# Splitting the first convolution's weight units: moved from GpSimd alone to ScalarE (high part) and VectorE (low part) inside the convolution loop

A Trainium2 kernel in raw Bass, reviewed for correctness before it was run.

## The reference

~~~python
import math
import jax, jax.numpy as jnp
from jax import lax
import numpy as np
D_MODEL = 1024
BATCH = 1
SEQ = 1024
DEPTH = 2
DEC_BATCH = 8
DEC_SEQ = 4
PAST_LEN = 256
PAGE_SIZE = 128
N_A_LAYERS = DEPTH // 2
N_B_LAYERS = DEPTH - N_A_LAYERS
N_HEADS = 16
HEAD_DIM = D_MODEL // N_HEADS
CONV_WIDTH = 31
D_FF = 256 * math.ceil(8 * D_MODEL / (3 * 256))
Q_BLOCK = 128
LOGIT_BIAS_INIT = -6.0
RMS_EPS = 1e-6
LN_EPS = 1e-5
kernel_name = 'yoco_conformer_conv_stick_breaking_step'
def rms_norm(x, g):
    xf = x.astype(jnp.float32)
    y = xf * lax.rsqrt(jnp.mean(xf * xf, axis=-1, keepdims=True) + RMS_EPS)
    return (y * g.astype(jnp.float32)).astype(x.dtype)
def layer_norm(x, g, b):
    xf = x.astype(jnp.float32)
    mu = jnp.mean(xf, axis=-1, keepdims=True)
    xc = xf - mu
    y = xc * lax.rsqrt(jnp.mean(xc * xc, axis=-1, keepdims=True) + LN_EPS)
    return (y * g.astype(jnp.float32) + b.astype(jnp.float32)).astype(x.dtype)
def swiglu(h, w_gate, w_up, w_down):
    return (jax.nn.silu(h @ w_gate) * (h @ w_up)) @ w_down
def conformer_conv(h, buf, w_pw1, b_pw1, w_dw, b_dw, ln_g, ln_b, w_pw2, b_pw2):
    a = h @ w_pw1 + b_pw1
    d = a.shape[-1] // 2
    u = a[..., :d] * jax.nn.sigmoid(a[..., d:])
    full = jnp.concatenate([buf.astype(u.dtype), u], axis=1)
    new_buf = full[:, full.shape[1] - (CONV_WIDTH - 1):]
    c = lax.conv_general_dilated(
        full, w_dw[:, None, :].astype(u.dtype), window_strides=(1,), padding='VALID',
        dimension_numbers=('NWC', 'WIO', 'NWC'), feature_group_count=d) + b_dw
    c = jax.nn.silu(layer_norm(c, ln_g, ln_b))
    return c @ w_pw2 + b_pw2, new_buf
def stick_breaking_weights(z, mask):
    log_beta = jax.nn.log_sigmoid(z)
    log_1m = jnp.where(mask, jax.nn.log_sigmoid(-z), 0.0)
    ax = z.ndim - 1
    tail = lax.cumsum(log_1m, axis=ax, reverse=True) - log_1m
    return jnp.where(mask, jnp.exp(log_beta + tail), 0.0)
def stick_breaking_prompt(q, k, v, bias):
    b, t, h, dh = q.shape
    nb = t // Q_BLOCK
    scale = 1.0 / math.sqrt(dh)
    q_blocks = q.reshape(b, nb, Q_BLOCK, h, dh).transpose(1, 0, 2, 3, 4)
    kpos = jnp.arange(t)
    bias_f = bias.astype(jnp.float32)[None, :, None, None]
    def block(args):
        q_blk, start = args
        z = jnp.einsum('bqhd,bkhd->bhqk', q_blk, k,
                       preferred_element_type=jnp.float32) * scale + bias_f
        qpos = start + jnp.arange(Q_BLOCK)
        mask = kpos[None, :] < qpos[:, None]
        a = stick_breaking_weights(z, mask)
        return jnp.einsum('bhqk,bkhd->bqhd', a, v.astype(jnp.float32)).astype(q.dtype)
    out = lax.map(block, (q_blocks, jnp.arange(nb) * Q_BLOCK))
    return out.transpose(1, 0, 2, 3, 4).reshape(b, t, h, dh)
def stick_breaking_sample(q, k_new, v_new, k_past, v_past, bias):
    p = k_past.shape[1]
    tn = q.shape[1]
    scale = 1.0 / math.sqrt(q.shape[-1])
    z = jnp.concatenate([
        jnp.einsum('bqhd,bkhd->bhqk', q, k_past, preferred_element_type=jnp.float32),
        jnp.einsum('bqhd,bkhd->bhqk', q, k_new, preferred_element_type=jnp.float32)],
        axis=-1) * scale + bias.astype(jnp.float32)[None, :, None, None]
    kpos = jnp.arange(p + tn)
    qpos = p + jnp.arange(tn)
    mask = kpos[None, :] < qpos[:, None]
    a = stick_breaking_weights(z, mask)
    out = (jnp.einsum('bhqk,bkhd->bqhd', a[..., :p], v_past.astype(jnp.float32))
           + jnp.einsum('bhqk,bkhd->bqhd', a[..., p:], v_new.astype(jnp.float32)))
    return out.astype(q.dtype)
def setup_inputs(seed: int = 0) -> dict:
    key = jax.random.key(seed)
    ks = jax.random.split(key, 32)
    f32 = jnp.float32
    n_pages = PAST_LEN // PAGE_SIZE
    n_used = DEC_BATCH * n_pages
    n_phys = n_used + max(1, n_used // 4)
    hd = N_HEADS * HEAD_DIM
    def nrm(k, shape, scale=1.0):
        return jax.random.normal(k, shape, f32) * scale
    page_table = jax.random.permutation(ks[5], n_phys)[:n_used].reshape(DEC_BATCH, n_pages).astype(jnp.int32)
    return {
        'x_prompt': nrm(ks[0], (BATCH, SEQ, D_MODEL)),
        'x_sample': nrm(ks[1], (DEC_BATCH, DEC_SEQ, D_MODEL)),
        'state_conv': nrm(ks[2], (N_A_LAYERS, DEC_BATCH, CONV_WIDTH - 1, D_MODEL), 0.5),
        'cache_k': nrm(ks[3], (n_phys, PAGE_SIZE, N_HEADS, HEAD_DIM)),
        'cache_v': nrm(ks[4], (n_phys, PAGE_SIZE, N_HEADS, HEAD_DIM)),
        'page_table': page_table,
        'norm_mix': 1.0 + nrm(ks[6], (DEPTH, D_MODEL), 0.02),
        'norm_ffn': 1.0 + nrm(ks[7], (DEPTH, D_MODEL), 0.02),
        'conv_w_pw1': nrm(ks[8], (N_A_LAYERS, D_MODEL, 2 * D_MODEL), D_MODEL ** -0.5),
        'conv_b_pw1': nrm(ks[9], (N_A_LAYERS, 2 * D_MODEL), 0.02),
        'conv_w_dw': nrm(ks[10], (N_A_LAYERS, CONV_WIDTH, D_MODEL), CONV_WIDTH ** -0.5),
        'conv_b_dw': nrm(ks[11], (N_A_LAYERS, D_MODEL), 0.02),
        'conv_ln_g': 1.0 + nrm(ks[12], (N_A_LAYERS, D_MODEL), 0.02),
        'conv_ln_b': nrm(ks[13], (N_A_LAYERS, D_MODEL), 0.02),
        'conv_w_pw2': nrm(ks[14], (N_A_LAYERS, D_MODEL, D_MODEL), D_MODEL ** -0.5),
        'conv_b_pw2': nrm(ks[15], (N_A_LAYERS, D_MODEL), 0.02),
        'kv_norm': 1.0 + nrm(ks[16], (D_MODEL,), 0.02),
        'w_kv': nrm(ks[17], (D_MODEL, 2 * hd), D_MODEL ** -0.5),
        'w_q': nrm(ks[18], (N_B_LAYERS, D_MODEL, hd), 0.5 * D_MODEL ** -0.5),
        'w_o': nrm(ks[19], (N_B_LAYERS, hd, D_MODEL), hd ** -0.5),
        'b_logit': LOGIT_BIAS_INIT + nrm(ks[24], (N_B_LAYERS, N_HEADS), 0.5),
        'ffn_w_gate': nrm(ks[20], (DEPTH, D_MODEL, D_FF), D_MODEL ** -0.5),
        'ffn_w_up': nrm(ks[21], (DEPTH, D_MODEL, D_FF), D_MODEL ** -0.5),
        'ffn_w_down': nrm(ks[22], (DEPTH, D_FF, D_MODEL), D_FF ** -0.5),
        'final_norm': 1.0 + nrm(ks[23], (D_MODEL,), 0.02),
    }
def reference(x_prompt, x_sample, state_conv, cache_k, cache_v, page_table,
              norm_mix, norm_ffn, conv_w_pw1, conv_b_pw1, conv_w_dw, conv_b_dw,
              conv_ln_g, conv_ln_b, conv_w_pw2, conv_b_pw2, kv_norm, w_kv, w_q, w_o,
              b_logit, ffn_w_gate, ffn_w_up, ffn_w_down, final_norm):
    xp, xs = x_prompt, x_sample
    dec_b, n_pages = page_table.shape
    hd = N_HEADS * HEAD_DIM
    k_past = cache_k[page_table].reshape(dec_b, n_pages * PAGE_SIZE, N_HEADS, HEAD_DIM)
    v_past = cache_v[page_table].reshape(dec_b, n_pages * PAGE_SIZE, N_HEADS, HEAD_DIM)
    def shared_kv(x):
        kv = rms_norm(x, kv_norm) @ w_kv
        b, t = x.shape[0], x.shape[1]
        return (kv[..., :hd].reshape(b, t, N_HEADS, HEAD_DIM),
                kv[..., hd:].reshape(b, t, N_HEADS, HEAD_DIM))
    conv_bufs_p, conv_bufs_s = [], []
    k_p = v_p = k_s = v_s = None
    for l in range(DEPTH):
        if l < N_A_LAYERS:
            prm = (conv_w_pw1[l], conv_b_pw1[l], conv_w_dw[l], conv_b_dw[l],
                   conv_ln_g[l], conv_ln_b[l], conv_w_pw2[l], conv_b_pw2[l])
            zero_buf = jnp.zeros((xp.shape[0], CONV_WIDTH - 1, xp.shape[-1]), xp.dtype)
            hp, bp = conformer_conv(rms_norm(xp, norm_mix[l]), zero_buf, *prm)
            hs, bs = conformer_conv(rms_norm(xs, norm_mix[l]), state_conv[l], *prm)
            conv_bufs_p.append(bp)
            conv_bufs_s.append(bs)
        else:
            if l == N_A_LAYERS:
                k_p, v_p = shared_kv(xp)
                k_s, v_s = shared_kv(xs)
            j = l - N_A_LAYERS
            qp = (rms_norm(xp, norm_mix[l]) @ w_q[j]).reshape(xp.shape[0], xp.shape[1], N_HEADS, HEAD_DIM)
            qs = (rms_norm(xs, norm_mix[l]) @ w_q[j]).reshape(xs.shape[0], xs.shape[1], N_HEADS, HEAD_DIM)
            op = stick_breaking_prompt(qp, k_p, v_p, b_logit[j])
            os_ = stick_breaking_sample(qs, k_s, v_s, k_past, v_past, b_logit[j])
            hp = op.reshape(xp.shape[0], xp.shape[1], hd) @ w_o[j]
            hs = os_.reshape(xs.shape[0], xs.shape[1], hd) @ w_o[j]
        xp = xp + hp
        xs = xs + hs
        xp = xp + swiglu(rms_norm(xp, norm_ffn[l]), ffn_w_gate[l], ffn_w_up[l], ffn_w_down[l])
        xs = xs + swiglu(rms_norm(xs, norm_ffn[l]), ffn_w_gate[l], ffn_w_up[l], ffn_w_down[l])
    y_prompt = rms_norm(xp, final_norm)
    y_sample = rms_norm(xs, final_norm)
    state_conv_prompt = jnp.stack(conv_bufs_p, axis=0)
    state_conv_sample = jnp.stack(conv_bufs_s, axis=0)
    return (y_prompt, y_sample, state_conv_prompt, state_conv_sample, k_p, v_p, k_s, v_s)
_drawn_inputs = setup_inputs
def setup_inputs(seed=0):
    import zlib
    import numpy as np
    out = dict(_drawn_inputs(seed))
    spreads = {}
    factors = {'cache_k': 3.433,
     'norm_ffn': 3.001,
     'conv_ln_g': 3.802,
     'conv_ln_b': 4.125,
     'kv_norm': 8.21,
     'w_q': 2.948,
     'final_norm': 8.446,
     'conv_b_pw2': 4.222}
    for name, (base, spread) in spreads.items():
        noise = np.random.default_rng([zlib.crc32(name.encode()), seed]).standard_normal(out[name].shape)
        drawn = base * np.exp(spread * noise) if base else spread * noise
        out[name] = __import__('jax').numpy.asarray(drawn.astype(out[name].dtype))
    for name, factor in factors.items():
        out[name] = (out[name] * factor).astype(out[name].dtype)
    return out
~~~

## The kernel before

This version passed the check below.

Parts that the change does not touch are left out, as marked.

~~~python
from contextlib import ExitStack
import numpy as np
import concourse.bass as bass
from concourse import mybir
F32 = mybir.dt.float32
F32R = mybir.dt.float32r
I32 = mybir.dt.int32
ALU = mybir.AluOpType
ACT = mybir.ActivationFunctionType
ds = bass.ds
P = 128
D = 1024
KC = D // P
SEQ = 1024
NB, NQ = 8, 4
NS = NB * NQ
T = SEQ + NS
NTG = 3
TG = T // NTG
PT2 = SEQ - 2 * TG
FC = 2816 // P
NG = FC // 2
H, DH = 16, 64
W = 31
PAD = W - 1
PE_TAPS = 7
LATE_PE_TAPS = (8, 16)
LOOP_CHUNKS = KC - 2
CONV_OPS = 2 * (W - PE_TAPS)
# ... lines 30 to 34 left out
SLOT = PAD + NQ
RMS_EPS, LN_EPS = 1e-6, 1e-5
RAW, RING = 2, 4
QT = 512
CLIP = 30.0
MASKED = -1e30
DEC_SPLIT = 6
NZ = 4
LEAD = 5
AT_TILES = 3
LN_EXP_SET = 6
PARAMS = [("g_mix0", 8), ("g_ffn0", 8), ("g_kv", 8), ("g_mix1", 8), ("g_ffn1", 8), ("g_final", 8),
          ("b_pw1", 16), ("b_dw", 8), ("ln_g", 8), ("ln_b", 8), ("b_pw2", 8), ("w_dw", 8 * W)]
NPAR = sum(n for _, n in PARAMS)
# ... lines 49 to 51 left out
U_K = U_FFN0 + 3 * FC
U_V = U_K + 8
U_Q = U_V + 8
U_O = U_Q + 8
U_O2 = U_O + 8
U_FFN1 = U_O2 + 8
UNITS = U_FFN1 + 3 * FC
UNITS_CONV = U_PW2
UNITS_ATT = U_O + 2
assert UNITS % 4 == 0 and UNITS_CONV % 4 == 0 and UNITS_ATT % 4 == 0 and U_FFN1 % 4 == 2
HEAD_CHUNKS = (
    ((3, 0, 4),), ((0, 0, 1), (2, 0, 3)), ((5, 2, 4),), ((1, 0, 2), (5, 0, 2)), ((4, 1, 4),), ((6, 3, 4),),
    ((4, 0, 1), (6, 0, 3)), ((7, 4, 4),), ((7, 0, 4),))
NCHUNK = len(HEAD_CHUNKS)
NATT = H * NCHUNK
PAIR = 2 * NCHUNK
REST_TILE = {3: 0, 5: 1, 1: 2, 4: 0, 6: 1, 7: 2}
SMALL_REST = {0: 0, 2: P + 1}
REST_FREE = {0: -2, 1: -7, 2: -2, 3: 0, 4: 1, 5: 4, 7: 4}
OUT_CHUNK = {NCHUNK + 3: 0, PAIR - 1: 1}
# ... lines 72 to 89 left out
PAIR_FIRST, FOUR_FIRST = layer_jobs(2), layer_jobs(4)
PAIR_LAST = [(u, tg) for u in range(KC - 2) for tg in range(NTG)] + \
            [(u, tg) for tg in range(NTG) for u in (KC - 2, KC - 1)]
OUT_JOBS = [(u, tg) for u in range(KC) for tg in range(2)] + [(u, 2) for u in range(KC)]
DEC_SCORES = {j: range(2 * j - 2, 2 * j) for j in range(1, 9)}
DEC_VALUES = {j: range(4 * (j - 12), 4 * (j - 12) + 4) for j in range(12, 16)}
DEC_CUM = 11
GROUP_JOBS = [(cc, tg) for cc in range(2) for tg in range(NTG)]
FIRST_GROUP_JOBS = [(cc, tg) for tg in range(NTG) for cc in range(2)]
# ... lines 99 to 106 left out
PASSED = [None]
def build(nc, x_t, params, wstream, conv_state, cache_kt, cache_v, page_table, bias_row, bias_dec,
          y_t, u_tail, us_tail, k_t, v_nat, k_scr, q_scr):
    ctx = ExitStack()
    def sem(name):
        return ctx.enter_context(nc.semaphore(name))
    def sb(name, shape, dt=F32, stack=None):
        return (stack or ctx).enter_context(nc.sbuf_tensor(name, shape, dt))
# ... lines 115 to 117 left out
    xl = sb("xl", [P, KC, T], F32R)
    w_raw = sb("w_raw", [P, RAW, KC * P])
    wh = sb("wh", [P, RING, KC * P], F32R)
    wl = sb("wl", [P, RING, KC * P], F32R)
    par = sb("par", [P, NPAR])
    eps = sb("eps", [P, 2])
# ... lines 124 to 183 left out
    banks = [ctx.enter_context(nc.psum_tensor(f"bank{i}", [P, 512], F32)) for i in range(8)]
    A, B, DN = banks[0:3], banks[3:6], banks[6:8]
    Z, TB = banks[0:NZ], banks[NZ:6]
# ... lines 187 to 195 left out
    def tgs(tg):
        return slice(tg * TG, (tg + 1) * TG)
    w_in = [sem(f"w_in{i}") for i in range(RAW)]
    w_hi = sem("w_hi")
    w_split = sem("w_split")
    w_done = sem("w_done")
    x_in = [sem(f"x_in{tg}") for tg in range(NTG)]
    par_in = sem("par_in")
# ... lines 204 to 222 left out
    class Glu:
# ... lines 224 to 228 left out
        init = sem("conv_init")
        conv = sem("conv_step")
        saved = [sem("conv_saved0"), sem("conv_saved1")]
        dec_saved = sem("conv_dec_saved")
# ... lines 233 to 310 left out
    def _(sp):
        def load_unit(u):
            wait_alone(sp, w_split, u + 1)
            sp.dma_start(w_raw[:, u % RAW], wstream[u]).then_inc(w_in[u % RAW], 16)
        def load_units(first, last):
            with sp.Fori(0, (last - first) // 4) as it:
                for s in range(4):
                    u = it * 4 + (first + s)
                    wait_alone(sp, w_split, u + 1)
                    sp.dma_start(w_raw[:, (first + s) % RAW], wstream[ds(u, 1)].rearrange("a p n -> (a p) n"))\
                      .then_inc(w_in[(first + s) % RAW], 16)
        load_units(0, UNITS_ATT)
        for n in range(2):
# ... lines 324 to 326 left out
        def load_head(it, e):
# ... lines 328 to 330 left out
            for part in range(2):
                for half in range(2):
                    sp.dma_start(q_sb[e][part][DH * half:DH * half + DH, :].bitcast(F32), q_scr[h, part])\
                      .then_inc(Att.q_in[e], 16)
            wait_count(sp, Att.av, used)
# ... lines 336 to 365 left out
        for n in range(4):
            load_values(n)
        unit = UNITS_ATT + 2
        for j, (u, tg) in enumerate(OUT_JOBS):
            if tg != 1 and unit < min(U_O + u + 5 + (8 if tg == 2 else 0), U_FFN1 + 2):
                load_unit(unit)
                unit += 1
            for n in DEC_SCORES.get(j, ()):
                if n + 4 < 2 * NB:
                    load_keys(n + 4)
            for n in DEC_VALUES.get(j, ()):
                if n + 4 < 2 * NB:
                    load_values(n + 4)
        while unit < U_FFN1 + 2:
            load_unit(unit)
            unit += 1
        load_units(U_FFN1 + 2, UNITS)
    @block.gpsimd
    def _(pool):
        pool.sem_inc(w_split, RAW)
        pool.memset(eps[:, 0:1], RMS_EPS).then_inc(consts, 1)
        pool.memset(eps[:, 1:2], LN_EPS).then_inc(consts, 1)
        pool.memset(mean_w[:], 1.0 / D).then_inc(consts, 1)
        pool.memset(neg_one[:], -1.0).then_inc(consts, 1)
        pool.memset(ident[:], 0.0).then_inc(const_steps, 1)
        pool.memset(neg_tri[:], -1.0).then_inc(const_steps, 1)
        pool.wait_ge(const_steps, 2)
        pool.affine_select(out=ident[:], in_=ident[:], compare_op=ALU.not_equal, fill=1.0, base=0,
                           pattern=[[-1, P]], channel_multiplier=1).then_inc(consts, 1)
        pool.affine_select(out=neg_tri[:], in_=neg_tri[:], compare_op=ALU.is_ge, fill=0.0, base=0,
                           pattern=[[-1, P]], channel_multiplier=1).then_inc(consts, 1)
        pool.memset(ub[:, 0:PAD], 0.0).then_inc(consts, 1)
        def split_unit(u):
            wait_alone(pool, w_in[u % RAW], (u // RAW + 1) * 16)
            wait_alone(pool, w_done, u + 2)
            pool.tensor_copy(wh[:, u % RING], w_raw[:, u % RAW]).then_inc(w_hi, 1)
            pool.wait_ge(w_hi, u + 1)
            pool.tensor_tensor(wl[:, u % RING], w_raw[:, u % RAW], wh[:, u % RING].bitcast(F32), ALU.subtract)\
                .then_inc(w_split, 1)
        def split_units(first, last):
            with pool.Fori(0, (last - first) // 4) as it:
                for s in range(4):
                    u = it * 4 + (first + s)
                    q, r = divmod(first + s, RAW)
                    pool.wait_ge(w_in[r], (it * (4 // RAW) + (q + 1)) * 16)
                    wait_alone(pool, w_done, u + 2)
                    slot = (first + s) % RING
                    pool.tensor_copy(wh[:, slot], w_raw[:, r]).then_inc(w_hi, 1)
                    pool.wait_ge(w_hi, u + 1)
                    pool.tensor_tensor(wl[:, slot], w_raw[:, r], wh[:, slot].bitcast(F32), ALU.subtract)\
                        .then_inc(w_split, 1)
        split_units(0, UNITS_CONV)
        pool.wait_ge(us_in, 16)
        w_all = par[:, off["w_dw"]:off["w_dw"] + KC * W].rearrange("p (c k) -> p c k", k=W)
        taps = q_dec[:].rearrange("p c b q -> p (c b q)").rearrange("p (n c b q) -> p n c b q", n=2, c=KC, b=NB)
        def decode_conv(part, chunks):
            count = part * 2 * W
            shape = [P, chunks.stop - chunks.start, NB, NQ]
            acc = cv[:, chunks, SEQ:T].rearrange("p c (b q) -> p c b q", q=NQ)
            def per_chunk(cols):
                return cols.unsqueeze(2).unsqueeze(3).to_broadcast(shape)
            bias = per_chunk(par[:, off["b_dw"] + chunks.start:off["b_dw"] + chunks.stop])
            pool.wait_ge(Glu.out, 3 + NTG * chunks.stop)
            for k in range(W):
                tap = taps[:, k % 2, chunks]
                if k >= 2:
                    pool.wait_ge(Glu.dec, count + 2 * k - 2)
                pool.tensor_tensor(tap, us[:, chunks, :, k:k + NQ], per_chunk(w_all[:, chunks, k]), ALU.mult)\
                    .then_inc(Glu.dec, 1)
                pool.wait_ge(Glu.dec, count + 2 * k + 1)
                pool.tensor_tensor(acc, tap, bias if k == 0 else acc, ALU.add).then_inc(Glu.dec, 1)
        decode_conv(0, slice(0, DEC_SPLIT))
        decode_conv(1, slice(DEC_SPLIT, KC))
        pool.wait_ge(Glu.dec, 4 * W)
        pool.memset(q_dec[:], 0.0).then_inc(q_zero, 1)
        split_units(UNITS_CONV, UNITS_ATT)
        pool.wait_ge(n_kv.ready, NTG * KC)
        pool.memset(mask_src, MASKED).then_inc(Att.mask_src, 1)
        pool.wait_ge(Att.mask_src, 1)
        pool.affine_select(out=mask_src, in_=mask_src, compare_op=ALU.is_ge, fill=0.0, base=0,
                           pattern=[[1, P]], channel_multiplier=-1).then_inc(Att.mask_src, 1)
        for n in range(2):
            pool.wait_ge(k_stored[n], 5 * 16 * (KC // 2))
        for n in range(6):
            pool.wait_ge(v_stored[n], 16 * (3 * KC // 6))
        pool.memset(v_sb[:, :, DH:2 * DH], 0.0).then_inc(Att.v_zero, 1)
        def att_weights(g):
            pool.wait_ge(Att.sig, g + 1)
# ... lines 454 to 479 left out
        for u in range(U_O + 7, U_FFN1 + 2):
            split_unit(u)
        split_units(U_FFN1 + 2, UNITS)
    @block.scalar
    def _(act):
# ... lines 485 to 487 left out
        for tg in range(NTG):
            act.dma_start(x[:, :, tgs(tg)], x_t[:, tgs(tg)].rearrange("(c p) t -> p c t", p=P)).then_inc(x_in[tg], 16)
        act.dma_start(par[:], params).then_inc(par_in, 16)
        act.dma_start(us[:], conv_state).then_inc(us_in, 16)
        act.sem_inc(Glu.saved[0], 16)
        act.sem_inc(Glu.saved[1], 16)
        act.sem_inc(Ffn.hi, 2)
        def square(n, j, tile):
            act.wait_ge(n.ssq, j + 1)
            act.activation(sq[:, j % 2], tile, ACT.Square).then_inc(n.sq, 1)
        def inv_rms(n, tg, bank):
            if tg:
                act.wait_ge(n.rstd, tg)
            act.wait_ge(n.ms, tg + 1)
            act.activation(lnv[:], bank[:, 0:TG], ACT.Ln, bias=eps[:, 0:1]).then_inc(n.ln, 1)
            act.wait_ge(n.ln, tg + 1)
            act.activation(rstd[:, tgs(tg)], lnv[:], ACT.Exp, scale=-0.5).then_inc(n.rstd, 1)
        def split_norm(n, tg):
            for c in range(KC):
                j = tg * KC + c
                act.wait_ge(n.xg, j + 1)
                act.activation(xh[:, c, tgs(tg)], xg[:, j % 3], ACT.Copy).then_inc(n.hi, 1)
        def norm(n, bank_of):
            table(LN_EXP_SET)
            for tg in range(NTG):
                inv_rms(n, tg, bank_of(tg))
                split_norm(n, tg)
        act.wait_ge(consts, 7)
        act.activation(ident_r[:], ident[:], ACT.Copy).then_inc(consts, 1)
        for tg in range(NTG):
            act.wait_ge(x_in[tg], 16)
            for c in range(KC):
                square(n_mix0, tg * KC + c, x[:, c, tgs(tg)])
        norm(n_mix0, lambda tg: A[tg])
        act.wait_ge(par_in, 16)
        act.wait_ge(n_mix0.ready, NTG * KC)
        def conv_chunk(it, u):
            c = it * 2 + u
            taps = pe_taps(c)
            wait_alone(act, Glu.taps, c + 1)
            for k in range(taps):
                mm = act.activation(diag(k), ident[:], ACT.Copy, scale=pcol("w_dw", c * W + (W - taps + k)))
            mm.then_inc(Glu.diag, 1)
            for tg in range(NTG):
                j = it * (2 * NTG) + (u * NTG + tg)
                act.wait_ge(Glu.done, j + 1)
                wait_alone(act, Glu.out, j + 3)
                act.activation(sq[:, tg % 2], B[tg][:, 0:TG], ACT.Sigmoid, bias=pcol("b_pw1", c + KC))\
                   .then_inc(Glu.sig, 1)
            wait_alone(act, Glu.out, it * (2 * NTG) + (u * NTG + 3 + NTG))
            act.dma_start(u_tail[ds(c, 1)].rearrange("a p n -> (a p) n"), ubs[u][:, SEQ:SEQ + PAD])\
               .then_inc(Glu.saved[u], 16)
            wait_alone(act, Glu.taps, c + 2)
            for h in range(2):
                ins = act.activation(cv[:, ds(c, 1), h * QT:(h + 1) * QT].rearrange("p a t -> p (a t)"), DN[h][:],
                                     ACT.Identity, bias=pcol("b_dw", c))
            ins.then_inc(Glu.init, 1)
        with act.Fori(0, LOOP_CHUNKS // 2) as it:
            conv_chunk(it, 0)
            conv_chunk(it, 1)
        conv_chunk(LOOP_CHUNKS // 2, 0)
        conv_chunk(LOOP_CHUNKS // 2, 1)
        act.dma_start(us_tail, us[:]).then_inc(Glu.dec_saved, 16)
        def ln_squares(tg):
            for c in range(KC):
                j = tg * KC + c
                act.wait_ge(Glu.cen, j + 1)
                act.wait_ge(Glu.sqr, j + 1)
                act.activation(sq[:, j % 2], cv[:, c, tgs(tg)], ACT.Square).then_inc(Glu.sq, 1)
        def ln_tail(tg):
            table(LN_EXP_SET)
            act.wait_ge(Glu.sqr, 2 + (tg + 1) * KC)
            if tg:
                act.wait_ge(Glu.rstd, tg)
            act.activation(lnv[:], DN[tg % 2][:, 0:TG], ACT.Ln, bias=eps[:, 1:2]).then_inc(Glu.ln, 1)
            act.wait_ge(Glu.ln, tg + 1)
            act.activation(rstd[:, tgs(tg)], lnv[:], ACT.Exp, scale=-0.5).then_inc(Glu.rstd, 1)
            for c in range(KC):
                j = tg * KC + c
                act.wait_ge(Glu.y, j + 1)
                if j >= 3:
                    act.wait_ge(Glu.ready, j - 2)
                act.activation(xg[:, j % 3], cv[:, c, tgs(tg)], ACT.Silu, bias=pcol("ln_b", c),
                               scale=pcol("ln_g", c)).then_inc(Glu.act, 1)
                act.wait_ge(Glu.act, j + 1)
                act.activation(xh[:, c, tgs(tg)], xg[:, j % 3], ACT.Copy).then_inc(Glu.hi, 1)
        ln_squares(0)
        ln_squares(1)
        ln_tail(0)
        ln_squares(2)
        ln_tail(1)
        ln_tail(2)
        def residual_squares(l, n):
            for j, (u, tg) in enumerate(FOUR_FIRST):
                act.wait_ge(l.out, l.base + j + 7)
                square(n, j, x[:, u, tgs(tg)])
        residual_squares(l_pw2, n_ffn0)
        norm(n_ffn0, lambda tg: DN[tg % 2])
        def ffn(f, n_next):
            def tile(it, jj, cc, parity, tg):
# ... lines 588 to 591 left out
                act.wait_ge(f.mul, j + 4)
                act.activation(hh[:, 2 * parity + cc, tgs(tg)], B[jj % 3][:, 0:TG], ACT.Copy).then_inc(f.hi, 1)
            def group(it, parity, jobs=GROUP_JOBS):
                for jj, (cc, tg) in enumerate(jobs):
# ... lines 596 to 612 left out
        def project_out(l, out, scr, stored, scale):
# ... lines 614 to 624 left out
            for j, (c, tg) in enumerate(PAIR_FIRST):
                if c >= 2 and tg == 0:
                    act.wait_ge(stored[c % 2], per_chunk * (c // 2))
                    if out is None:
                        act.wait_ge(q_bd, 2 * (c - 1))
                n = TG if tg < NTG - 1 else PT2
                act.wait_ge(l.done, l.base + j + 1)
                act.activation(stage[:, c % 2, tgs(tg)], banks[j % 6][:, 0:TG], ACT.Copy, scale=scale)
                act.activation(stage_h[:, c % 2, tg * TG:tg * TG + n], banks[j % 6][:, 0:n], ACT.Copy, scale=scale)\
                   .then_inc(l.out, 1)
                if c and tg == NTG - 1:
                    store(c - 1)
            store(KC - 1)
# ... lines 638 to 648 left out
        for j, (c, tg) in enumerate(PAIR_LAST):
            if tg == 0 and c < 2:
                act.wait_ge(k_stored[c], 5 * 16 * (KC // 2))
            elif tg == 0:
                act.wait_ge(v_turn, 3 * (c - 1))
            act.wait_ge(l_v.done, l_v.base + j + 1)
            act.activation(stage[:, c % 2, tgs(tg)], banks[j % 6][:, 0:TG], ACT.Copy).then_inc(l_v.out, 1)
            if tg == NTG - 1 and 0 < c < KC - 1:
                store_values(c - 1)
        for tg in range(NTG):
# ... lines 659 to 670 left out
        def att_evict(g):
            act.wait_ge(Att.turn, g + 1)
            wait_count(act, Att.av, g + 1 - AT_TILES)
            act.activation(at_sb[:, g % AT_TILES], TB[g % 2][:], ACT.Copy).then_inc(Att.at[0], 1)
        def att_out(g):
            it, qt = g // PAIR, OUT_CHUNK[g % PAIR]
            act.wait_ge(Att.av, g + 1)
            act.activation(xh[:, it, qt * QT:(qt + 1) * QT], DN[qt][:], ACT.Copy).then_inc(Att.o_hi, 1)
        act.wait_ge(Att.const, 2)
        for slot in range(-LEAD, NATT):
            if 0 <= slot + 1 < NATT and (slot + 1) % 2 == 0:
                att_evict(slot + 1)
            if slot + LEAD < NATT:
                att_sigmoids(slot + LEAD)
            if slot >= 0 and slot % PAIR in OUT_CHUNK:
                att_out(slot)
        table(LN_EXP_SET)
        def dec_softplus():
# ... lines 689 to 697 left out
        def dec_out():
            act.wait_ge(Dec.pv, 4 + 2 * NB + KC)
            for e in range(2):
                rows = slice(DH * e, DH * e + DH)
                act.activation(xh[rows, :, SEQ:T].rearrange("p c (b q) -> p c b q", q=NQ),
                               DN[0][rows, :].rearrange("p (c b e q) -> p c b e q", c=KC, b=NB, e=2)[:, :, :, e],
                               ACT.Copy).then_inc(Dec.o_hi, 1)
        for j, (u, tg) in enumerate(OUT_JOBS):
            act.wait_ge(l_o.out, l_o.base + j + 7)
# ... lines 707 to 728 left out
    def _(v):
        v.sem_inc(Glu.out, 3)
        v.sem_inc(Glu.conv, 2 * CONV_OPS)
        v.sem_inc(Lin.out, 6)
        v.sem_inc(v_copy, 2)
# ... lines 734 to 742 left out
        def normalise(n, g_name, tg):
            if n.rstd is not None:
                v.wait_ge(n.rstd, tg + 1)
            for c in range(KC + 1):
# ... lines 747 to 749 left out
                        v.wait_ge(n.ready, j - 2)
                    v.scalar_tensor_tensor(out=xg[:, j % 3], in0=x[:, c, tgs(tg)], scalar=pcol(g_name, c),
                                           in1=rstd[:, tgs(tg)], op0=ALU.mult, op1=ALU.mult).then_inc(n.xg, 1)
                if c:
                    v.wait_ge(n.hi, j)
                    v.tensor_tensor(xl[:, c - 1, tgs(tg)], xg[:, (j - 1) % 3],
                                    xh[:, c - 1, tgs(tg)].bitcast(F32), ALU.subtract).then_inc(n.ready, 1)
        clear_ssq(n_mix0)
        for tg in range(NTG):
            for c in range(KC):
                add_square(n_mix0, tg, tg * KC + c)
        v.wait_ge(par_in, 16)
        for tg in range(NTG):
            normalise(n_mix0, "g_mix0", tg)
        v.wait_ge(us_in, 16)
        v.wait_ge(consts, 7)
        v.memset(ssq[:, 0:PAD], 0.0).then_inc(ub_pad, 1)
        v.wait_ge(ub_pad, 1)
        def glu_rows(half, u):
            c = half * 2 + u
            for tg in range(NTG):
                v.wait_ge(Glu.sig, c * NTG + (tg + 1))
                if tg == 0:
                    v.wait_ge(Glu.saved[u], half * 16 + 16)
                    v.wait_ge(Glu.conv, c * CONV_OPS + CONV_OPS)
                n = TG if tg < NTG - 1 else PT2
                ins = v.scalar_tensor_tensor(out=ubs[u][:, PAD + tg * TG:PAD + tg * TG + n], in0=A[tg][:, 0:n],
                                             scalar=pcol("b_pw1", c), in1=sq[:, tg % 2, 0:n],
                                             op0=ALU.add, op1=ALU.mult)
                if tg == NTG - 1:
                    row = us[:, c, :, PAD:SLOT] if isinstance(c, int) else \
                        us[:, ds(c, 1), :, PAD:SLOT].rearrange("p a b q -> p (a b) q")
                    ins = v.scalar_tensor_tensor(
                        out=row, in0=A[tg][:, PT2:TG].rearrange("p (b q) -> p b q", q=NQ), scalar=pcol("b_pw1", c),
                        in1=sq[:, tg % 2, PT2:TG].rearrange("p (b q) -> p b q", q=NQ), op0=ALU.add, op1=ALU.mult)
                ins.then_inc(Glu.out, 1)
        def conv(half, u):
            c = half * 2 + u
            v.wait_ge(Glu.init, c + 1)
            done = conv_ops_before(c) + 2 * CONV_OPS
            for k in range(W - pe_taps(c)):
                tap = par[:, off["w_dw"] + c * W + k:off["w_dw"] + c * W + k + 1] if isinstance(c, int) else \
                    par[:, ds(c * W + (off["w_dw"] + k), 1)]
                for h in range(2):
                    out = cv[:, c, h * QT:(h + 1) * QT] if isinstance(c, int) else \
                        cv[:, ds(c, 1), h * QT:(h + 1) * QT].rearrange("p a t -> p (a t)")
                    if k:
                        v.wait_ge(Glu.conv, done + (2 * k + h - 1))
                    v.scalar_tensor_tensor(out=out, in0=ubs[u][:, h * QT + k:h * QT + k + QT], scalar=tap, in1=out,
                                           op0=ALU.mult, op1=ALU.add).then_inc(Glu.conv, 1)
        glu_rows(0, 0)
        with v.Fori(0, KC // 2 - 1) as it:
            glu_rows(it, 1)
            conv(it, 0)
            glu_rows(it + 1, 0)
            conv(it, 1)
        glu_rows(KC // 2 - 1, 1)
        conv(KC // 2 - 1, 0)
        conv(KC // 2 - 1, 1)
        def ln_centre(tg):
            v.wait_ge(Glu.mean, tg + 1)
            for c in range(KC):
                v.tensor_tensor(cv[:, c, tgs(tg)], cv[:, c, tgs(tg)], A[tg][:, 0:TG], ALU.subtract)\
                 .then_inc(Glu.cen, 1)
        def ln_scale(tg):
            v.wait_ge(Glu.rstd, tg + 1)
            for c in range(KC + 1):
                j = tg * KC + c
                if c < KC:
                    v.tensor_tensor(cv[:, c, tgs(tg)], cv[:, c, tgs(tg)], rstd[:, tgs(tg)], ALU.mult)\
                     .then_inc(Glu.y, 1)
                if c:
                    v.wait_ge(Glu.hi, j)
                    v.tensor_tensor(xl[:, c - 1, tgs(tg)], xg[:, (j - 1) % 3],
                                    xh[:, c - 1, tgs(tg)].bitcast(F32), ALU.subtract).then_inc(Glu.ready, 1)
        ln_centre(0)
        ln_centre(1)
        ln_scale(0)
        ln_centre(2)
        ln_scale(1)
        ln_scale(2)
        def residual(l, n, bias):
            clear_ssq(n)
            for j, (u, tg) in enumerate(FOUR_FIRST):
                xt = x[:, u, tgs(tg)]
                v.wait_ge(l.done, l.base + j + 1)
                if bias:
                    v.scalar_tensor_tensor(out=xt, in0=banks[j % 6][:, 0:TG], scalar=pcol(bias, u),
                                           in1=xt, op0=ALU.add, op1=ALU.add).then_inc(l.out, 1)
                else:
                    v.tensor_tensor(xt, banks[j % 6][:, 0:TG], xt, ALU.add).then_inc(l.out, 1)
                if j:
                    add_square(n, FOUR_FIRST[j - 1][1], j - 1)
            add_square(n, NTG - 1, KC * NTG - 1)
        v.wait_ge(Glu.saved[1], 16 * (KC // 2 + 1))
# ... lines 845 to 847 left out
        def ffn(f, n_next):
            def group(it, parity, jobs=GROUP_JOBS):
                for jj, (cc, tg) in enumerate(jobs):
# ... lines 851 to 854 left out
                    v.wait_ge(f.hi, j + 3)
                    slot = 2 * parity + cc
                    v.tensor_tensor(hl[:, slot, tgs(tg)], hidden, hh[:, slot, tgs(tg)].bitcast(F32),
                                    ALU.subtract).then_inc(f.lo, 1)
            def down(it):
                for c in range(KC):
# ... lines 861 to 884 left out
        def stage_lo(l, c, tg):
            n = TG if tg < NTG - 1 else PT2
            v.wait_ge(l.out, l.base + 6 + tiles_until(PAIR_FIRST, c, tg))
            if c >= 2 and tg == 0:
                v.wait_ge(k_stored[c % 2] if l is l_k else q_stored[c % 2], (5 if l is l_k else 4) * 16 * (c // 2))
            cols = slice(tg * TG, tg * TG + n)
            v.tensor_tensor(stage_l[:, c % 2, cols], stage[:, c % 2, cols], stage_h[:, c % 2, cols].bitcast(F32),
                            ALU.subtract).then_inc(kq_lo, 1)
        for c, tg in PAIR_FIRST:
            stage_lo(l_k, c, tg)
# ... lines 895 to 932 left out
        def att_out(g):
            it, qt = g // PAIR, OUT_CHUNK[g % PAIR]
            cols = slice(qt * QT, (qt + 1) * QT)
            v.wait_ge(Att.o_hi, 2 * it + qt + 1)
            v.tensor_tensor(xl[:, it, cols], DN[qt][:], xh[:, it, cols].bitcast(F32), ALU.subtract)\
             .then_inc(Att.o_lo, 1)
        for n in range(2):
# ... lines 940 to 949 left out
        v.wait_ge(Att.const, 2)
        for slot in range(-LEAD, NATT):
            if 0 <= slot + 1 < NATT and (slot + 1) % 2:
                att_evict(slot + 1)
            if 0 <= slot + LEAD - 1 < NATT:
                att_rest(slot + LEAD - 1)
            if slot >= 0 and slot % PAIR in OUT_CHUNK:
                att_out(slot)
        def dec_max():
            for n, (i, rows) in enumerate(((2, NS), (1, P), (0, P))):
# ... lines 960 to 964 left out
        def dec_out():
            v.wait_ge(Dec.o_hi, 2)
            for e in range(2):
                rows = slice(DH * e, DH * e + DH)
                v.tensor_tensor(xl[rows, :, SEQ:T].rearrange("p c (b q) -> p c b q", q=NQ),
                                DN[0][rows, :].rearrange("p (c b e q) -> p c b e q", c=KC, b=NB, e=2)[:, :, :, e],
                                xh[rows, :, SEQ:T].bitcast(F32).rearrange("p c (b q) -> p c b q", q=NQ),
                                ALU.subtract).then_inc(Dec.o_lo, 1)
        v.wait_ge(Att.a, NATT)
        clear_ssq(n_ffn1)
# ... lines 975 to 993 left out
    def _(pe):
        pe.sem_inc(w_done, RING)
        pe.sem_inc(Glu.sqr, 2)
        pe.sem_inc(Glu.taps, 1)
# ... lines 998 to 1000 left out
        def unit_ready(u):
            pe.wait_ge(w_split, u + (1 + RAW))
        def project(slot, tg, bank, done, release, ready=None, between=None):
            out = bank[:, 0:TG]
            first = True
            for k in range(KC):
                if ready is not None:
                    pe.wait_ge(ready[0], ready[1] + k + 1)
                w = slice(k * P, (k + 1) * P)
                for i, (a, b) in enumerate(((wh, xh), (wh, xl), (wl, xh))):
                    mm = pe.matmul(out, a[:, slot, w], b[:, k, tgs(tg)], start=(k == 0 and i == 0),
                                   stop=(k == KC - 1 and i == 2))
                    if first and release:
                        mm.then_inc(w_done, 1)
                    first = False
                if between is not None:
                    between(k)
            if done is not None:
                mm.then_inc(done, 1)
        def mean_square(n, tg, bank, count):
            pe.wait_ge(n.ssq, 2 + count)
            pe.matmul(bank[:, 0:TG], mean_w[:], ssq[:, tgs(tg)], start=True, stop=True).then_inc(n.ms, 1)
        def linear(l, first_unit, jobs, ready, after=None):
            for j, (u, tg) in enumerate(jobs):
# ... lines 1025 to 1027 left out
                release = j == 0 or jobs[j - 1] == (u - 1, NTG - 1)
                new_group = ready is not None and j == jobs.index((0, tg))
                project((first_unit + u) % RING, tg, banks[j % 6], l.done, release, (ready, tg * KC) if new_group else None)
                if after is not None:
                    after(j)
        pe.wait_ge(consts, 7)
        for tg in range(NTG):
            mean_square(n_mix0, tg, A[tg], (tg + 1) * KC)
        def conv_chunk(it, u):
            unit_ready(it * 4 + 2 * u)
            unit_ready(it * 4 + (2 * u + 1))
# ... lines 1039 to 1051 left out
        for it in range(KC // 2):
            conv_chunk(it, 0)
            conv_chunk(it, 1)
        pe.wait_ge(Glu.out, 3 + NTG * KC)
        for c in range(KC):
            pe.wait_ge(Glu.conv, conv_ops_before(c + 1) + 2 * CONV_OPS)
            if c == 0 or c == DEC_SPLIT:
                pe.wait_ge(Glu.dec, 2 * W if c == 0 else 4 * W)
# ... lines 1060 to 1063 left out
        for tg in range(NTG):
            for c in range(KC):
                pe.wait_ge(Glu.sq, tg * KC + c + 1)
                if tg == 2 and c == 0:
                    pe.wait_ge(Glu.ln, 1)
                pe.matmul(DN[tg % 2][:, 0:TG], mean_w[:], sq[:, (tg * KC + c) % 2], start=(c == 0), stop=(c == KC - 1))\
# ... lines 1070 to 1079 left out
        def ffn(f, first_unit, n_in, n_next):
            def gate_up(it, unit, parity, ready):
                jobs = GROUP_JOBS if ready is None else FIRST_GROUP_JOBS
                for jj, (cc, tg) in enumerate(jobs):
                    if tg == 0:
                        unit_ready(unit + 2 * cc)
                        unit_ready(unit + (2 * cc + 1))
                    pe.wait_ge(f.lo, it * 6 + (f.hidden + jj + 1))
                    s = (first_slot[parity] + 2 * cc) % RING
                    before_done = jj == 0 or (cc == 1 and jobs[jj - 1] == (0, NTG - 1))
                    project(s, tg, A[jj % 3], None, before_done, (ready, tg * KC) if cc == 0 and ready else None)
                    project(s + 1, tg, B[jj % 3], f.up, tg == NTG - 1)
            def down_tile(s, parity, c, tg, n, it, release):
                pe.wait_ge(f.add, it * 24 + (f.outs + n + 1))
                first = True
                for kk in range(2):
                    w = slice(((c % 4) * 2 + kk) * P, ((c % 4) * 2 + kk + 1) * P)
                    for i, (a, b) in enumerate(((wh, hh), (wh, hl), (wl, hh))):
                        mm = pe.matmul(DN[n % 2][:, 0:TG], a[:, s + c // 4, w], b[:, 2 * parity + kk, tgs(tg)],
                                       start=first, stop=(kk == 1 and i == 2))
                        if first and release:
                            mm.then_inc(w_done, 1)
                        first = False
                mm.then_inc(f.down, 1)
            def down(it, unit, s, parity):
                pe.wait_ge(f.lo, it * 6 + (f.hidden + 9))
                for c in range(KC):
                    if c % 4 == 0:
                        unit_ready(unit + c // 4)
                    for tg in range(NTG):
                        down_tile(s, parity, c, tg, c * NTG + tg, it, c % 4 == 0 and tg == 0)
            s0 = first_unit % RING
            first_slot = {0: s0}
            gate_up(0, first_unit, 0, n_in.ready)
            for it in range(NG // 2):
                base = it * 12 + (first_unit + 4)
                first_slot = {1: s0, 0: (s0 + 2) % RING}
                gate_up(it * 2 + 1, base, 1, None)
                down(it * 2, base + 4, s0, 0)
                gate_up(it * 2 + 2, base + 6, 0, None)
                down(it * 2 + 1, base + 10, (s0 + 2) % RING, 1)
            unit = first_unit + 3 * FC - 2
            unit_ready(unit)
# ... lines 1123 to 1215 left out
        def dec_cum():
# ... lines 1217 to 1221 left out
            pe.matmul(Z[2][0:NS, :], neg_tri[0:NS, 0:NS], ds_sb[0:NS, 2], start=False, stop=True,
                      skip_group_check=True).then_inc(Dec.cum, 1)
            pe.matmul(Z[1][:, :], neg_one[0:NS, :], ds_sb[0:NS, 2], start=False, stop=True,
                      skip_group_check=True).then_inc(Dec.cum, 1)
            pe.matmul(Z[0][:, :], neg_one[0:NS, :], ds_sb[0:NS, 2], start=False, stop=True,
                      skip_group_check=True).then_inc(Dec.cum, 1)
        def dec_new_values():
            pe.wait_ge(Dec.a_mask, 2 * KC)
            for c in range(KC):
                pe.matmul(DN[0][:, c * 64:(c + 1) * 64], vnew[:, c * P:(c + 1) * P],
                          da_sb[0:NS, 2, c * 64:(c + 1) * 64], start=False, stop=True, skip_group_check=True)                  .then_inc(Dec.pv, 1)
        def dec_values(n, c):
            b, j = divmod(n, 2)
# ... lines 1235 to 1284 left out
def kernel(x_prompt, x_sample, state_conv, cache_k, cache_v, page_table, norm_mix, norm_ffn, conv_w_pw1, conv_b_pw1,
# ... lines 1286 to 1322 left out
    args = [nc.dram_tensor(name, v.shape, mybir.dt.from_np(v.dtype), kind="ExternalInput").ap()
            for name, v in ins.items()]
    args += [nc.dram_tensor(name, shape, F32, kind="ExternalOutput").ap() for name, shape in outs.items()]
    args += [nc.dram_tensor(name, (H, 2, DH, SEQ), F32, kind="Internal").ap() for name in ("k_split", "q_split")]
# ... lines 1327 to 1337 left out
~~~

## The change

GpSimd now splits only the first ring of four pointwise weight units and then turns to the decode convolution, so that work can start earlier. The other twelve units of the first pointwise layer are split inside the chunk loop. ScalarE rounds each unit into `wh` with a Copy, and VectorE subtracts to form `wl` after convolution taps 6 and 14. The semaphores `w_in`, `w_hi`, `w_split` and `w_done` keep their old counts, so the loader and TensorE are unchanged, and GpSimd takes the splitting back at `UNITS_CONV`.

~~~diff
--- before.py
+++ after.py
@@ -413,9 +413,9 @@
                     pool.tensor_copy(wh[:, slot], w_raw[:, r]).then_inc(w_hi, 1)
                     pool.wait_ge(w_hi, u + 1)
                     pool.tensor_tensor(wl[:, slot], w_raw[:, r], wh[:, slot].bitcast(F32), ALU.subtract)\
                         .then_inc(w_split, 1)
-        split_units(0, UNITS_CONV)
+        split_units(0, RING)
         pool.wait_ge(us_in, 16)
         w_all = par[:, off["w_dw"]:off["w_dw"] + KC * W].rearrange("p (c k) -> p c k", k=W)
         taps = q_dec[:].rearrange("p c b q -> p (c b q)").rearrange("p (n c b q) -> p n c b q", n=2, c=KC, b=NB)
         def decode_conv(part, chunks):
@@ -520,9 +520,14 @@
                 square(n_mix0, tg * KC + c, x[:, c, tgs(tg)])
         norm(n_mix0, lambda tg: A[tg])
         act.wait_ge(par_in, 16)
         act.wait_ge(n_mix0.ready, NTG * KC)
-        def conv_chunk(it, u):
+        def split_hi(it, u, i):
+            unit, slot = it * 4 + (2 * u + 4 + i), 2 * u + i
+            wait_alone(act, w_in[i], (it * 2 + (u + 3)) * 16)
+            wait_alone(act, w_done, unit + 2)
+            act.activation(wh[:, slot], w_raw[:, i], ACT.Copy).then_inc(w_hi, 1)
+        def conv_chunk(it, u, split=True):
             c = it * 2 + u
             taps = pe_taps(c)
             wait_alone(act, Glu.taps, c + 1)
             for k in range(taps):
@@ -536,18 +541,22 @@
                    .then_inc(Glu.sig, 1)
             wait_alone(act, Glu.out, it * (2 * NTG) + (u * NTG + 3 + NTG))
             act.dma_start(u_tail[ds(c, 1)].rearrange("a p n -> (a p) n"), ubs[u][:, SEQ:SEQ + PAD])\
                .then_inc(Glu.saved[u], 16)
+            if split:
+                split_hi(it, u, 0)
             wait_alone(act, Glu.taps, c + 2)
             for h in range(2):
                 ins = act.activation(cv[:, ds(c, 1), h * QT:(h + 1) * QT].rearrange("p a t -> p (a t)"), DN[h][:],
                                      ACT.Identity, bias=pcol("b_dw", c))
             ins.then_inc(Glu.init, 1)
+            if split:
+                split_hi(it, u, 1)
         with act.Fori(0, LOOP_CHUNKS // 2) as it:
             conv_chunk(it, 0)
             conv_chunk(it, 1)
-        conv_chunk(LOOP_CHUNKS // 2, 0)
-        conv_chunk(LOOP_CHUNKS // 2, 1)
+        conv_chunk(LOOP_CHUNKS // 2, 0, split=False)
+        conv_chunk(LOOP_CHUNKS // 2, 1, split=False)
         act.dma_start(us_tail, us[:]).then_inc(Glu.dec_saved, 16)
         def ln_squares(tg):
             for c in range(KC):
                 j = tg * KC + c
@@ -782,9 +791,13 @@
                     ins = v.scalar_tensor_tensor(
                         out=row, in0=A[tg][:, PT2:TG].rearrange("p (b q) -> p b q", q=NQ), scalar=pcol("b_pw1", c),
                         in1=sq[:, tg % 2, PT2:TG].rearrange("p (b q) -> p b q", q=NQ), op0=ALU.add, op1=ALU.mult)
                 ins.then_inc(Glu.out, 1)
-        def conv(half, u):
+        def split_lo(half, u, i):
+            unit, slot = half * 4 + (2 * u + 4 + i), 2 * u + i
+            v.wait_ge(w_hi, unit + 1)
+            v.tensor_tensor(wl[:, slot], w_raw[:, i], wh[:, slot].bitcast(F32), ALU.subtract).then_inc(w_split, 1)
+        def conv(half, u, split=True):
             c = half * 2 + u
             v.wait_ge(Glu.init, c + 1)
             done = conv_ops_before(c) + 2 * CONV_OPS
             for k in range(W - pe_taps(c)):
@@ -796,17 +809,19 @@
                     if k:
                         v.wait_ge(Glu.conv, done + (2 * k + h - 1))
                     v.scalar_tensor_tensor(out=out, in0=ubs[u][:, h * QT + k:h * QT + k + QT], scalar=tap, in1=out,
                                            op0=ALU.mult, op1=ALU.add).then_inc(Glu.conv, 1)
+                if split and k in (6, 14):
+                    split_lo(half, u, k // 14)
         glu_rows(0, 0)
         with v.Fori(0, KC // 2 - 1) as it:
             glu_rows(it, 1)
             conv(it, 0)
             glu_rows(it + 1, 0)
             conv(it, 1)
         glu_rows(KC // 2 - 1, 1)
-        conv(KC // 2 - 1, 0)
-        conv(KC // 2 - 1, 1)
+        conv(KC // 2 - 1, 0, split=False)
+        conv(KC // 2 - 1, 1, split=False)
         def ln_centre(tg):
             v.wait_ge(Glu.mean, tg + 1)
             for c in range(KC):
                 v.tensor_tensor(cv[:, c, tgs(tg)], cv[:, c, tgs(tg)], A[tg][:, 0:TG], ALU.subtract)\
~~~

## The check

The check is the build for the chip, then a run in the instruction-level simulator with its race detector on. The run must end, and the outputs must be finite and agree with the reference within bounds. The ways it can end:

A. it passes
B. a data race: two accesses to the same memory (SBUF, PSUM or DRAM) that nothing orders, a PSUM bank conflict among them
C. a semaphore race: a wait that different increments can meet, or an increment or clear that is not ordered with a wait and can change what the wait sees
D. deadlock or hang: instructions wait on each other for ever, whether the build finds the cycle, the simulator stops, or the run times out
E. NaN or inf turns up in an output or on the way
F. wrong values: finite, but they differ from the reference by more than the check allows
G. a read of memory that was never written or still holds another tile's data, or an access out of bounds
H. the build refuses the kernel: no space, an operand or instruction that the hardware rules do not allow, or a check of the builder such as low-precision accumulation
I. the chip stops the program with an error

## The review, before the run

`UNITS_CONV` is taken as 16: eight chunks with two units each.

**Coverage and indices.** `split_hi` runs for it 0..2, u 0..1, i 0..1, with `unit = it * 4 + (2 * u + 4 + i)`, which gives 4..15 once each. Slot `2 * u + i` equals unit % 4, and raw slot `i` equals unit % 2. The load count `(it * 2 + (u + 3)) * 16` equals (unit // 2 + 1) * 16. VectorE has 24 taps in the looped chunks, so k = 6 and k = 14 both occur, and `k // 14` gives 0 and 1. The last two chunks pass `split=False`. Safe.

**Ring reuse.** For chunk c, unit 2c+4 waits for `w_done` 2c+6, which chunk c's own projections reach. Unit 2c+5 waits for 2c+7, the first matmul of chunk c+1. `wl` inherits this order through `w_hi`. `w_raw` is reloaded only after `w_split`, which follows both reads. Safe, assuming the hidden PE chunk code releases units as the feed-forward code does.

**Deadlock.** ScalarE, at the end of chunk c, waits for PE to start chunk c+1. That start needs units 2c+2 and 2c+3, whose low parts come from VectorE's `conv` of chunk c-1 (from GpSimd when c = 0). That `conv` needs only ScalarE work already done. VectorE reaches `conv` of chunk c after `glu_rows` of chunk c+1, so both its `w_hi` values are already present. No cycle found.

**`w_split` changing hands.** GpSimd gives units 0..3 and VectorE gives 4..15. VectorE's first increment follows `glu_rows(0, 1)`, which needs chunk 1 on PE and so `w_split` 6, unit 3 included. At the return, `decode_conv(1, ...)` waits for all 24 tiles in `Glu.out`. That implies chunk 7 was projected and units 14 and 15 split. Both ends are ordered, and so is `w_hi` at unit 16.

**`w_hi` at the first hand-over: least trust.** GpSimd still runs `pool.tensor_copy(...).then_inc(w_hi, 1)` and then `pool.wait_ge(w_hi, u + 1)`. For unit 3 that wait is for 4. ScalarE's first increment belongs to unit 4 and should be the fifth.

What ScalarE waited for:
- `w_in[0]` >= 48: unit 4 has landed. SP issued that load at `w_split` 5, so units 0, 1 and 2 are split, but not 3.
- `w_done` >= 6: initial 4 plus chunk 0's two releases, which need units 0 and 1.
- `Glu.done` and `Glu.out` of chunk 0: again only units 0 and 1.

No chain leads from GpSimd's unit 3 copy to ScalarE's unit 4 increment. The value 4 can be units 0, 1, 2, 3 or units 0, 1, 2, 4. In the second case the unit 3 subtraction is let go before its own copy into `wh[:, 3]` has finished. The old code had one incrementing engine, so the question did not arise. As the architecture page of the Trainium skill says, engines run independent streams ordered only by semaphores, so usual speed does not count.

In time the gap is wide. Unit 3's copy waits for `w_done` 5, PE's first matmul of chunk 0, while ScalarE must see all 144 projection matmuls of that chunk. Values in the simulated run should therefore be right. A detector that judges semaphore order by happens-before should still object. A separate high-part semaphore for ScalarE, or a ScalarE wait until `w_split` covers unit 3, would close this.

**Earlier decode convolution.** GpSimd touches `cv[:, chunks, SEQ:T]`, `us` of finished chunks and `q_dec`. ScalarE and VectorE write only columns 0..1023 of `cv` and later chunks of `us`. `Glu.out` carries the order, and `par_in` through VectorE. No conflict seen.

**Numerics and operands.** A ScalarE Copy into float32r and a VectorE subtraction are already used for `xh` and `xl`. All operands start at partition 0 and the dtypes match existing uses. No unwritten read found.

Chances: A 24%, B 5%, C 62%, D 4%, E 0.5%, F 2%, G 0.5%, H 1.5%, I 0.5%.

Forecast: C.

## The result

The version failed with a semaphore race.

~~~text
SemaphoreRace: Activation (I-2113) increments semaphore 103:w_hi from 4 to 5 and is not ordered after Pool (I-857)'s wait for it >= 4, which can be met by Pool (I-855) (incremented it to 4) and also by this update: on hardware the wait may pass after either.
~~~

## The repair

A later version passed the same check. Against the failing version:

~~~diff
--- before.py
+++ after.py
@@ -191,18 +191,19 @@
         o += n
     def pcol(name, c):
         if isinstance(c, int):
             return par[:, off[name] + c:off[name] + c + 1]
         return par[:, ds(c + off[name], 1)]
     def tgs(tg):
         return slice(tg * TG, (tg + 1) * TG)
     w_in = [sem(f"w_in{i}") for i in range(RAW)]
     w_hi = sem("w_hi")
+    w_hi_conv = sem("w_hi_conv")
     w_split = sem("w_split")
     w_done = sem("w_done")
     x_in = [sem(f"x_in{tg}") for tg in range(NTG)]
     par_in = sem("par_in")
     us_in = sem("us_in")
     consts = sem("consts")
     const_steps = sem("const_steps")
     class Norm:
         def __init__(self, name):
@@ -409,18 +410,19 @@
                     q, r = divmod(first + s, RAW)
                     pool.wait_ge(w_in[r], (it * (4 // RAW) + (q + 1)) * 16)
                     wait_alone(pool, w_done, u + 2)
                     slot = (first + s) % RING
                     pool.tensor_copy(wh[:, slot], w_raw[:, r]).then_inc(w_hi, 1)
                     pool.wait_ge(w_hi, u + 1)
                     pool.tensor_tensor(wl[:, slot], w_raw[:, r], wh[:, slot].bitcast(F32), ALU.subtract)\
                         .then_inc(w_split, 1)
         split_units(0, RING)
+        pool.sem_inc(w_hi, UNITS_CONV - RING)
         pool.wait_ge(us_in, 16)
         w_all = par[:, off["w_dw"]:off["w_dw"] + KC * W].rearrange("p (c k) -> p c k", k=W)
         taps = q_dec[:].rearrange("p c b q -> p (c b q)").rearrange("p (n c b q) -> p n c b q", n=2, c=KC, b=NB)
         def decode_conv(part, chunks):
             count = part * 2 * W
             shape = [P, chunks.stop - chunks.start, NB, NQ]
             acc = cv[:, chunks, SEQ:T].rearrange("p c (b q) -> p c b q", q=NQ)
             def per_chunk(cols):
                 return cols.unsqueeze(2).unsqueeze(3).to_broadcast(shape)
@@ -519,19 +521,19 @@
             for c in range(KC):
                 square(n_mix0, tg * KC + c, x[:, c, tgs(tg)])
         norm(n_mix0, lambda tg: A[tg])
         act.wait_ge(par_in, 16)
         act.wait_ge(n_mix0.ready, NTG * KC)
         def split_hi(it, u, i):
             unit, slot = it * 4 + (2 * u + 4 + i), 2 * u + i
             wait_alone(act, w_in[i], (it * 2 + (u + 3)) * 16)
             wait_alone(act, w_done, unit + 2)
-            act.activation(wh[:, slot], w_raw[:, i], ACT.Copy).then_inc(w_hi, 1)
+            act.activation(wh[:, slot], w_raw[:, i], ACT.Copy).then_inc(w_hi_conv, 1)
         def conv_chunk(it, u, split=True):
             c = it * 2 + u
             taps = pe_taps(c)
             wait_alone(act, Glu.taps, c + 1)
             for k in range(taps):
                 mm = act.activation(diag(k), ident[:], ACT.Copy, scale=pcol("w_dw", c * W + (W - taps + k)))
             mm.then_inc(Glu.diag, 1)
             for tg in range(NTG):
                 j = it * (2 * NTG) + (u * NTG + tg)
@@ -788,19 +790,19 @@
                 if tg == NTG - 1:
                     row = us[:, c, :, PAD:SLOT] if isinstance(c, int) else \
                         us[:, ds(c, 1), :, PAD:SLOT].rearrange("p a b q -> p (a b) q")
                     ins = v.scalar_tensor_tensor(
                         out=row, in0=A[tg][:, PT2:TG].rearrange("p (b q) -> p b q", q=NQ), scalar=pcol("b_pw1", c),
                         in1=sq[:, tg % 2, PT2:TG].rearrange("p (b q) -> p b q", q=NQ), op0=ALU.add, op1=ALU.mult)
                 ins.then_inc(Glu.out, 1)
         def split_lo(half, u, i):
             unit, slot = half * 4 + (2 * u + 4 + i), 2 * u + i
-            v.wait_ge(w_hi, unit + 1)
+            v.wait_ge(w_hi_conv, unit - (RING - 1))
             v.tensor_tensor(wl[:, slot], w_raw[:, i], wh[:, slot].bitcast(F32), ALU.subtract).then_inc(w_split, 1)
         def conv(half, u, split=True):
             c = half * 2 + u
             v.wait_ge(Glu.init, c + 1)
             done = conv_ops_before(c) + 2 * CONV_OPS
             for k in range(W - pe_taps(c)):
                 tap = par[:, off["w_dw"] + c * W + k:off["w_dw"] + c * W + k + 1] if isinstance(c, int) else \
                     par[:, ds(c * W + (off["w_dw"] + k), 1)]
                 for h in range(2):
~~~

## Which parts matter

Each of these was run through the same check:

- only the part of the repair at lines 200 to 200 (from `w_split = sem("w_split")`) of the failing version: failed with a semaphore race, as before
- only the part of the repair at lines 418 to 418 (from `pool.wait_ge(us_in, 16)`) of the failing version: failed with a semaphore race, as before
- the repair without its part at lines 418 to 418 (from `pool.wait_ge(us_in, 16)`) of the failing version: deadlocked ("DeadlockException: Deadlock detected! / simulate(): machine quiescent with 8 timeline(s) still parked — deadlock: /   core 0 I-1131: parked on SemWait { wait: SyncWait { sync_type: semaphore, id: 103, ant_name: Some("w_hi"), wait_mode: sem_ge_reg, wait_value: None, wait_reg: Some("Pool_tmp_1128") }, receive_overhead_ns: 35 }")
- the repair without its part at lines 528 to 528 (from `act.activation(wh[:, slot], w_raw[:, i], ACT.Copy).then_inc(w_hi, 1)`) of the failing version: failed with a semaphore race, as before
- the repair without its part at lines 797 to 797 (from `v.wait_ge(w_hi, unit + 1)`) of the failing version: passed the check

## Why

**The fault.** After the change, two engines increment `w_hi`, and one of GpSimd's waits does not tell them apart.

GpSimd still runs `split_units(0, RING)`, which is one trip of four steps for units 0 to 3. Each step does `pool.tensor_copy(wh[:, slot], w_raw[:, r]).then_inc(w_hi, 1)` and then `pool.wait_ge(w_hi, u + 1)`. The fourth step, unit 3, waits for 4. The new ScalarE line `act.activation(wh[:, slot], w_raw[:, i], ACT.Copy).then_inc(w_hi, 1)` counts on the same semaphore, first for unit 4 (it = 0, u = 0, i = 0).

In the simulated run that first increment came fifth. This matches "from 4 to 5" in the message, with Pool's fourth copy as the increment to 4. The check asks whether it had to come fifth. Before it, ScalarE has waited for:

- `w_in[0]` >= 48, the third load into raw slot 0, which is unit 4. SP issues that load at `w_split` >= 5. The semaphore starts at `RAW` = 2, so three splits are done: units 0, 1 and 2.
- `w_done` >= 6, which is the initial 4 and two releases by chunk 0's matmuls. Those need units 0 and 1.
- the `Glu` counts of chunk 0, which need the same two units.

None of these follows GpSimd's wait for 4. The value 4 can be made of units 0, 1, 2, 3 or of units 0, 1, 2, 4. In the second case the wait passes while the copy into `wh[:, 3]` is unfinished. TensorE's conv-chunk lines are partly left out, but the message agrees with this chain.

**The repair.** ScalarE now increments `w_hi_conv`, so every increment of `w_hi` comes from Pool. This cures the fault, since the wait for 4 can be met only by Pool's own four copies. The parts run as follows:

- Line 528, the ScalarE increment, removes the race. Without it the race stays. The declaration at line 200 is needed for its name, and alone it changes nothing.
- Line 418, `pool.sem_inc(w_hi, UNITS_CONV - RING)`, does not touch the race: alone, the race stays. It replaces the twelve counts that ScalarE no longer gives. In code order, GpSimd first takes `w_hi` to 4, later copies unit 16 and takes it to 5, then waits for 17 in `split_units(UNITS_CONV, UNITS_ATT)`. The only remaining increments lie behind that wait on the same engine. The run without this part deadlocked, with a parked wait on `w_hi` held in a Pool register.
- Line 797, the VectorE wait, is not needed for the check: the repair without it passed. There, VectorE's wait on `w_hi` is met by the `sem_inc` and says nothing of ScalarE's copy. The order comes from elsewhere. VectorE runs `glu_rows` of chunk c+1 before `conv` of chunk c and waits there on `Glu.sig`. ScalarE gives those counts after both `split_hi` calls of chunk c. The new wait states the dependency directly: `unit - (RING - 1)` runs from 1 for unit 4 to 12 for unit 15.

**Not settled.** The tool printed one race. The runs do not show whether ScalarE's later increments of `w_hi`, or its hand-back to GpSimd at unit 16, would also have been refused. `w_split` is still passed from GpSimd to VectorE and back in the version that passed.

## On a chip

If ScalarE's unit 4 copy finished before GpSimd's unit 3 copy, the unit 3 subtraction could start on a chip before its copy had completed, and `wl[:, 3]` could be wrong; this follows from the code and the tool's "on hardware the wait may pass after either". It is unlikely in time, because unit 3's copy waits for its load and TensorE's first release, while ScalarE first waits for all of chunk 0's projections. The GPSIMD Engine Reference page of the Trainium skill measures stale reads only when a different Q7 core wrote the bytes, and these two operations use the same partitions, so whether bytes would really be stale is not shown.

## The review in hindsight

The review was right, and it named the semaphore, the wait and the two engines that the tool later printed. The deciding step was to list what ScalarE had waited for before its first increment and to convert each wait into unit numbers: "units 0, 1 and 2 are split, but not 3". From that came "No chain leads from GpSimd's unit 3 copy to ScalarE's unit 4 increment". It also kept the wide gap in time apart from the question of order, instead of letting the gap close the suspicion.

One flaw lies in its proposed cure. "A separate high-part semaphore for ScalarE" by itself leaves GpSimd's later absolute waits short by twelve, and the run without `pool.sem_inc` deadlocked. The line `pool.wait_ge(w_hi, u + 1)` with u = 16 would have shown this. Its other proposal, a ScalarE wait on `w_split` past unit 3, was not run.

Its remark that VectorE reaches `conv` of chunk c after `glu_rows` of chunk c+1 also explains why the repair passed without the change to the VectorE wait.

## What to carry to other kernels

When work moves from one engine to another and both go on counting on one semaphore, take the old engine's last wait before the hand-over and ask whether the new engine's first increment is ordered after that wait, not merely late in time. Convert every wait that the new engine makes into the items it proves finished, and see whether the last item is among them. If the new engine gets its own semaphore, move the waits for its items to that semaphore, and make up the missing counts on the old one where later waits use absolute values, or those waits may never be met.
